# A change to a kernel

A Trainium2 kernel in raw Bass. Each change is traced through the code before it is run; then its result is given, and at the end why.

## The inputs

From the reference program:

~~~python
D_MODEL = 1024
BATCH = 1
SEQ = 256
DEPTH = 4
DEC_BATCH = 1
DEC_SEQ = 64
PAST_LEN = 128
CHUNK = 64
N_MIXERS = 3
N_A = (DEPTH + 2) // 3
N_B = (DEPTH + 1) // 3
N_C = DEPTH // 3
NORM_EPS = 1e-6
ROPE_THETA = 500000.0
Q_BLOCK = 128
A_HEADS = 16
A_HEAD_DIM = 64
A_KV_HEADS = 2
A_ROT = A_HEAD_DIM // 4
IDX_HEADS = 8
IDX_DIM = 64
IDX_ROT = IDX_DIM // 4
TOPK_MAX = 256
A_O_Q = A_HEADS * A_HEAD_DIM
A_O_K = A_O_Q + A_KV_HEADS * A_HEAD_DIM
A_O_V = A_O_K + A_KV_HEADS * A_HEAD_DIM
A_O_QI = A_O_V + IDX_HEADS * IDX_DIM
A_O_KI = A_O_QI + IDX_DIM
A_IN = A_O_KI + IDX_HEADS
B_HEAD_DIM = 64
B_HEADS = D_MODEL // B_HEAD_DIM
B_DECAY_LORA = 64
B_ICL_LORA = 64
B_GATE_LORA = 128
B_GN_EPS = 64e-5
C_HEADS = 16
C_NOPE = 64
C_ROPE = 32
C_V = 64
C_Q_RANK = 512
C_KV_RANK = 256
C_IN = C_Q_RANK + C_KV_RANK + C_ROPE
D_FF = 2816
CONV_W = 3
kernel_name = 'hybrid_dsa_rwkv7_mla_convffn_step'
F32 = jnp.float32
~~~

The reference program's inputs, by name, type and shape:

~~~text
x_prompt: float32 [1, 256, 1024]
x_sample: float32 [1, 64, 1024]
cache_a_k: float32 [2, 1, 128, 2, 64]
cache_a_v: float32 [2, 1, 128, 2, 64]
cache_a_idx: float32 [2, 1, 128, 64]
state_b_wkv: float32 [1, 1, 16, 64, 64]
state_b_shift: float32 [1, 1, 1024]
cache_c_latent: float32 [1, 1, 128, 256]
cache_c_rope: float32 [1, 1, 128, 32]
state_ffn_conv: float32 [4, 1, 2, 5632]
n_mix: float32 [4, 1024]
n_ffn: float32 [4, 1024]
n_final: float32 [1024]
a_w_in: float32 [2, 1024, 1864]
a_w_out: float32 [2, 1024, 1024]
b_mu: float32 [1, 6, 1024]
b_w_rkv: float32 [1, 3, 1024, 1024]
b_w0: float32 [1, 1024]
b_w1: float32 [1, 1024, 64]
b_w2: float32 [1, 64, 1024]
b_a0: float32 [1, 1024]
b_a1: float32 [1, 1024, 64]
b_a2: float32 [1, 64, 1024]
b_g1: float32 [1, 1024, 128]
b_g2: float32 [1, 128, 1024]
b_k_k: float32 [1, 1024]
b_k_a: float32 [1, 1024]
b_r_k: float32 [1, 16, 64]
b_ln_w: float32 [1, 1024]
b_ln_b: float32 [1, 1024]
b_w_out: float32 [1, 1024, 1024]
c_w_in: float32 [1, 1024, 800]
c_g_q: float32 [1, 512]
c_g_kv: float32 [1, 256]
c_w_uq: float32 [1, 512, 1536]
c_w_ukv: float32 [1, 256, 2048]
c_w_out: float32 [1, 1024, 1024]
f_w_up: float32 [4, 1024, 5632]
f_w_conv: float32 [4, 3, 5632]
f_b_conv: float32 [4, 5632]
f_w_down: float32 [4, 2816, 1024]
~~~

## The kernel

This version passes the check below. Parts that the changes do not touch are left out, as marked.

~~~python
from contextlib import ExitStack
import numpy as np
import concourse.bass as bass
from concourse import mybir
F32 = mybir.dt.float32
F32R = mybir.dt.float32r
ALU = mybir.AluOpType
ACT = mybir.ActivationFunctionType
D, KD = 1024, 8
SEQ, DEC, PAST = 256, 64, 128
T = DEC + SEQ
KEYS = PAST + T
# ... lines 13 to 16 left out
PAIRS = 8
EARLY = 3
# ... lines 19 to 27 left out
for _name, _rows in VECS:
    VOFF[_name] = _n
# ... lines 30 to 36 stand in the diff
COFF, _n = {}, 0
for _name, _w in CONSTS:
# ... lines 39 to 41 left out
def constants():
    c = np.zeros((128, NCONST), np.float32)
    def put(name, a):
        o, w = COFF[name]
        c[:a.shape[0], o:o + w] = a
# ... lines 47 to 51 left out
    def tables(rot):
        half = rot // 2
        inv = np.float32(500000.0) ** (-np.arange(half, dtype=np.float32) / np.float32(half))
        ang = (pos[:, None] * inv[None, :]).astype(np.float32)
        return np.cos(ang).T, np.sin(ang).T
    def rotate(rot, base, n, m):
        p = np.zeros((n, m), np.float32)
# ... lines 59 to 69 stand in the diff
    rot = rotate(32, (64,), 96, 96)
    placed = np.zeros((128, 96), np.float32)
    placed[96:128] = rot[64:96]
    put("place_rot", placed)
    cos, sin = tables(16)
# ... lines 75 to 86 stand in the diff
    in0 = np.arange(128)[None, :] < ((q // 64 + 1) * 64)[:, None]
    in1 = np.arange(256)[None, :] < (((q + 128) // 64 + 1) * 64)[:, None]
    put("valid0", np.where(in0, 0.0, INVALID))
    put("valid1", np.where(in1, 0.0, INVALID))
    put("off0", np.where(in0, 0.0, OFF))
# ... lines 92 to 98 left out
    put("mt_incl", (r <= s).astype(np.float32))
    put("eye", (r == s).astype(np.float32))
    keep = np.ones((128, T), np.float32)
    keep[:, ::CHUNK] = 0.0
    put("scan_keep", keep)
# ... lines 104 to 109 stand in the diff
        self.layer = None
def vec_rows(ap):
# ... lines 112 to 115 left out
def build(nc, i_, o_):
# ... lines 117 to 126 left out
    for layer in range(DEPTH):
# ... lines 128 to 164 left out
        for m, half in DOWN_ORDER:
# ... lines 166 to 175 left out
    with ExitStack() as ctx:
# ... lines 177 to 179 left out
        def size(shape):
            b = 4
            for x in shape[1:]:
                b *= x
            return -(-b // 64) * 64
# ... lines 185 to 188 left out
        def sem(name):
# ... lines 190 to 198 left out
        XH = sb("XH", [128, KD, T], F32R)
        XL = sb("XL", [128, KD, T], F32R)
# ... lines 201 to 205 left out
        rstd = sb("rstd", [128, T])
# ... lines 207 to 212 left out
            def take(name, shape, dt=F32):
                t = at(name, shape, dt, pos[0])
                pos[0] += size(shape)
                assert pos[0] <= limit, (name, pos[0], limit)
                return t
            return take
        def C(name, rows=128):
            o, w = COFF[name]
            return con[0:rows, o:o + w]
        def vcol(name, j):
            return V[:, VOFF[name] + j:VOFF[name] + j + 1]
        take = region(over)
        vrows = take("vrows", [128, VGROUPS, 128])
        xin = take("xin", [128, 3, D])
        take = region(over)
# ... lines 228 to 234 left out
        take = region(over)
        OH = take("OH", [128, KD, T], F32R)
        OL = take("OL", [128, KD, T], F32R)
        QT = take("QT", [128, 2, 2, T])
        LS2 = take("LS2", [128, 2, 960])
        negmax = take("negmax", [128, 3, 8])
        sums = take("sums", [128, 3, 8])
        rsum = take("rsum", [128, 3, 8])
# ... lines 243 to 249 stand in the diff
        KT = take("KT", [128, 2, KEYS])
        KIT = take("KIT", [128, KEYS])
        QIT = take("QIT", [128, 4, T])
        VTf = take("VTf", [128, T])
# ... lines 254 to 271 left out
        QD = take("QD", [128, PAIRS, T])
        cosr = take("cosr", [128, T])
        sinr = take("sinr", [128, T])
        take = region(attn_end)
        KC = take("KC", [96, 16, KEYS])
        VC = take("VC", [128, 4, D])
        KPE = take("KPE", [96, T])
        lato = take("lato", [128, 3, 256])
        ropeo = take("ropeo", [128, 3, 96])
        take = region(over)
        CQ = take("CQ", [128, 6, T])
# ... lines 283 to 287 left out
        take = region(over)
# ... lines 289 to 324 left out
        Z = [Z0, Z1]
# ... lines 326 to 330 left out
        take = region(over + 9 * size([128, KD, T]) + size([128, T]) + size([128, KD, 5]) + size([128, KD]) + size([128, 16]) + size([16, 128]))
        ysum, vsum, yroot, yinv = (take(nm, [128, KD]) for nm in ("ysum", "vsum", "yroot", "yinv"))
        psum = [ctx.enter_context(nc.psum_tensor(f"bank{b}", [128, 512], F32)) for b in range(8)]
        w_raw = [sem("w_raw0"), sem("w_raw1")]
        (w_hi, w_lo, mm_done, con_in, vec_in, x_in, cache_in, stored) = map(
            sem, "w_hi w_lo mm_done con_in vec_in x_in cache_in stored".split())
        (vt_ready, v_copied, xt_ready, x_done, sq_done, ssq_done, ms_done, rms_done, xn_done) = map(
            sem, "vt_ready v_copied xt_ready x_done sq_done ssq_done ms_done rms_done xn_done".split())
        (u_evac, c2_done, hist_done, ust_done, ffn_step, silu_done, g_done, ust_turned, ust_copied) = map(
            sem, "u_evac c2_done hist_done ust_done ffn_step silu_done g_done ust_turned ust_copied".split())
        (tile_evac, perm_done, cos_done, rope_done, turned, turned_in, rows_out, dots_done, relu_done, score_done,
         mask_done, mask_copied) = map(sem, ("tile_evac perm_done cos_done rope_done turned turned_in rows_out dots_done "
                                             "relu_done score_done mask_done mask_copied").split())
# ... lines 344 to 351 stand in the diff
                NORMS += [("cq", 4), ("ckv", 2)]
# ... lines 353 to 355 left out
        for layer in range(DEPTH):
# ... lines 357 to 376 left out
        for layer in range(DEPTH):
# ... lines 378 to 381 left out
        (mix_done, rkv_evac, lora_in, lora_mid, lora_act, lora_out, lora_evac, shift_set, shift_turned, shift_out) = map(
            sem, "mix_done rkv_evac lora_in lora_mid lora_act lora_out lora_evac shift_set shift_turned shift_out".split())
        (lw_done, cc_done, decay_done, lwp_done, prev_done, kk_raw, kk_sq, hs_done, hs_root, bonus_in, bonus_out, rec_ready) = map(
            sem, "lw_done cc_done decay_done lwp_done prev_done kk_raw kk_sq hs_done hs_root bonus_in bonus_out rec_ready".split())
        (state_in, rec_begun, rec_pe, rec_act, rec_dve, kb_done, p0_done, iqt_done, y_sq, y_var, y_root, y_normed, y_parts) = map(
            sem, "state_in rec_begun rec_pe rec_act rec_dve kb_done p0_done iqt_done y_sq y_var y_root y_normed y_parts".split())
        state_stored, gate_done = sem("state_stored"), sem("gate_done")
        (placed, cqn_done, lat_parts, mla_turned, mla_cached, kc_rope, latf_done) = map(
            sem, "placed cqn_done lat_parts mla_turned mla_cached kc_rope latf_done".split())
# ... lines 391 to 427 left out
        def over_pairs(name):
# ... lines 429 to 434 stand in the diff
        block = ctx.enter_context(nc.Block())
        @block.sync
        def _(sp):
# ... lines 438 to 452 left out
            while n < N:
                s = slabs[n]
                if s.kind == "up":
                    layer = s.layer
                    w = i_["f_w_up"][layer]
                    with sp.Fori(0, NF // 2) as i:
                        for j in range(2):
                            wait_free(i * 2 + (n + j))
                            dst = raw[(n + j) % 2][:, 0:2048].rearrange("p (k w) -> p k w", w=256)
                            for h in range(2):
                                src = w[:, bass.ds((i * 2 + j) * 128 + h * DFF, 128)].rearrange("(k p) n -> p k n", p=128)
                                sp.dma_start(dst[:, :, h * 128:h * 128 + 128], src).then_inc(w_raw[(n + j) % 2], 16)
# ... lines 465 to 474 left out
        A_ROPE = (0, 1, 3, 5, 6, 7, 8, 9, 10, 11, 12, 13, 14, 15, 16)
        R0, E0, Q0, ROWS_BEFORE = {}, {}, {}, {}
        r_, e_, q_, w_ = 0, 0, 0, 0
        for layer in range(DEPTH):
# ... lines 479 to 490 left out
        def _(pool):
            chain = Chain(pool, pool_c)
            stores = [0]
            def store(dst, src):
                pool.dma_start(dst, src).then_inc(stored, 16)
# ... lines 496 to 508 left out
            def squares(j, n_tiles=8):
                for k in range(n_tiles):
# ... lines 511 to 516 left out
                    else:
# ... lines 518 to 529 stand in the diff
                    "p (r h f) -> p r h f", r=2, h=2)
# ... lines 531 to 533 left out
                ins.then_inc(pads_set, 1)
                pool.wait_ge(rstd_done, norm_of[layer, "ffn"] + 1)
                def step(f, j, first):
# ... lines 537 to 540 left out
                    pool.wait_ge(u_raw, f + (F0 + 1))
# ... lines 542 to 558 left out
            def pool_rwkv(layer):
                s0 = first_slab[layer, "mix"]
                pool.wait_ge(mm_done, done_after[s0 + 11])
                for dst, src in ((L1[:, :, 0:64], i_["b_w1"][0].rearrange("(k p) n -> p k n", p=128)),
# ... lines 563 to 565 left out
                    pool.dma_start(dst, src).then_inc(lora_in, 16)
# ... lines 567 to 591 left out
                def state_out(name, src, s_):
                    dst = o_[name][0, 0].rearrange("(q e) i j -> e i q j", e=2)
                    for e in range(2):
                        pool.dma_start(dst[e], src[64 * e:64 * e + 64, :, :]).then_inc(s_, 16)
# ... lines 596 to 617 left out
            def pool_mla(layer):
                E, Rb, Q = E0[layer], R0[layer], Q0[layer]
                pool.wait_ge(x_done, 8 * xs_of[norm_of[layer, "mix"]] + 8)
                chain(pool.memset(cr[:, :], 0.0))
                pool.dma_start(cl[:, :], i_["cache_c_latent"][0, 0]).then_inc(cache_in, 16)
                pool.dma_start(cr[:, 64:96], i_["cache_c_rope"][0, 0]).then_inc(cache_in, 16)
# ... lines 624 to 630 stand in the diff
                pool.wait_ge(kc_rope, 1)
                for z, (c, n_) in enumerate(TILES):
# ... lines 633 to 645 stand in the diff
                    if inst:
                        pool.wait_ge(x_done, 8 * xs_of[norm_of[layer, "mix"]] + 8)
                    for dup in range(2):
                        for g in range(2):
                            pool.dma_start(ck[:, g, dup, :], i_["cache_a_k"][inst, 0, :, g, :]).then_inc(cache_in, 16)
# ... lines 651 to 660 stand in the diff
                            dst = [o_[q][inst, 0] for q in ("a_k_sample", "a_v_sample", "a_idx_sample")]
                        else:
                            dst = [o_[q][inst, 0, 128 * (z - 1):128 * z] for q in ("a_k_prompt", "a_v_prompt", "a_idx_prompt")]
                        store(dst[0].rearrange("p g d -> p (g d)"), Ko[0:n_, z, :])
# ... lines 665 to 675 stand in the diff
                    squares(norm_of[layer, "ffn"])
# ... lines 677 to 684 left out
            for z, (c, n_) in enumerate(TILES):
                pool.wait_ge(y_copied, KD)
# ... lines 687 to 690 left out
        def _(pe):
            ident, ones = C("ident"), C("ones")
# ... lines 693 to 697 left out
            def product(out, n, c0, xh, xl, m=128, start=True, stop=True, before=None):
                wh, wl = parts(n)
                kt = slabs[n].kt
                for k in range(kt):
                    if before:
                        before(k)
                    a, b = wh[:, k, c0:c0 + m], wl[:, k, c0:c0 + m]
                    pe.matmul(out, a, xh(k), start=(start and k == 0), stop=False)
                    pe.matmul(out, a, xl(k), start=False, stop=False)
                    last = pe.matmul(out, b, xh(k), start=False, stop=(stop and k == kt - 1))
                last.then_inc(mm_done, 1)
# ... lines 709 to 827 left out
            def dsa(layer):
                inst, s0, jn = layer // 3, first_slab[layer, "mix"], norm_of[layer, "mix"]
                E, Rb, Q = E0[layer], R0[layer], Q0[layer]
                slab_of = [0, 0, 0, 1, 1, 2, 2, 3, 3] + [4 + j // 2 for j in range(8)]
                col_of = [0, 128, 136, 0, 128, 0, 128, 0, 128] + [128 * (j % 2) for j in range(8)]
                def project(t):
# ... lines 834 to 856 stand in the diff
                turn(psum[3][:, 256:384], ci[:, :, :].rearrange("p u d -> p (u d)")).then_inc(turned, 1)
                pe.wait_ge(rope_done, Rb + 3)
                pe.wait_ge(rows_scaled, inst + 1)
# ... lines 860 to 866 left out
                pe.wait_ge(rope_done, Rb + 7)
                pe.wait_ge(turned_in, inst + 1)
                pe.wait_ge(rows_out, ROWS_BEFORE[layer] + 3)
                for h2 in range(4):
                    if h2 >= 2:
                        pe.wait_ge(relu_done, 8 * inst + 2 * h2 - 2)
                    rows = [slice(64 * e, 64 * e + 64) for e in range(2)]
# ... lines 874 to 876 left out
                    for e in range(2):
                        pe.matmul(psum[banks[e][0]][:, 128:384], QIT[rows[e], h2, 192:320], KIT[rows[e], 192:448], start=True, stop=True)
                    for e in range(2):
                        pe.matmul(psum[banks[e][1]][0:64, 0:192], QIT[rows[e], h2, 0:64], KIT[rows[e], 0:192], start=True, stop=True
                                  ).then_inc(dots_done, 1)
# ... lines 882 to 888 stand in the diff
                        pe.wait_ge(relu_done, 8 * inst + 8)
                    qk(Q + p, lambda e: QD[64 * e:64 * e + 64, p, :], lambda e: KT[64 * e:64 * e + 64, p // 4, :], 64)
                pair_qk(0)
                pair_qk(1)
                for p in range(PAIRS):
                    if p + EARLY < PAIRS:
                        project(9 + EARLY + p)
# ... lines 896 to 903 stand in the diff
            def pe_rwkv(layer):
                s0 = first_slab[layer, "mix"]
                pe.wait_ge(shift_set, 1)
                pe.transpose(psum[6][0:16, 0:128], sho[:, :], ident).then_inc(shift_turned, 1)
# ... lines 908 to 916 left out
                for a in range(3):
                    r_ = (slice(0, 64), slice(64, 128), slice(0, 128))[a]
                    c_ = (slice(0, 64), slice(64, 128), slice(128, 256))[a]
# ... lines 920 to 930 left out
                def head_sums(src, base_, wait, free):
                    for k in range(KD):
                        wait(k)
                        free(k)
                        pe.matmul(psum[k % 4][:, 0:T], C("headsum"), src[:, k, :], start=True, stop=True).then_inc(hs_done, 1)
# ... lines 936 to 1106 left out
            def pe_mla(layer):
                s0, jn = first_slab[layer, "mix"], norm_of[layer, "mix"]
                E, Rb, Q = E0[layer], R0[layer], Q0[layer]
# ... lines 1110 to 1118 left out
                pe.wait_ge(tile_evac, E + 7)
                kpe = qraw[:, Rb % 2, :]
                pe.matmul(psum[3][0:96, 0:T], C("place"), kpe, start=True, stop=True)
                pe.matmul(psum[1][0:96, 0:T], C("place_rot"), kpe, start=True, stop=True).then_inc(perm_done, 1)
# ... lines 1123 to 1130 left out
                pe.wait_ge(rope_done, Rb + 1)
                pe.wait_ge(rms_done, norm_of[layer, "ckv"] + 1)
                pe.wait_ge(mla_cached, 1)
                for z, (c, n_) in enumerate(TILES):
# ... lines 1135 to 1137 left out
                    turn(b[0:n_, 256:352], KPE[:, c:c + n_]).then_inc(rows_turned, 1)
                pe.wait_ge(lat_parts, 1)
                for j in range(2):
# ... lines 1141 to 1143 left out
                    for st, c in enumerate((0, 128, 192, 320)):
                        e_ = 7 + 12 * j + st
                        pe.wait_ge(tile_evac, E + e_ - 1)
# ... lines 1147 to 1153 left out
                    for h in range(8):
                        e_ = 11 + 12 * j + h
                        pe.wait_ge(tile_evac, E + e_ - 1)
                        product(psum[0 if e_ % 2 == 0 else 2][:, 0:KEYS], n, 128 * h, lambda k: LATH[:, k, :], lambda k: LATL[:, k, :])
# ... lines 1158 to 1175 stand in the diff
                        pe.wait_ge(kc_rope, 1)
                        pe.wait_ge(mla_cached, 1)
                        pe.wait_ge(rows_out, ROWS_BEFORE[layer] + 3)
                        pe.wait_ge(placed, 1)
                    qk(Q + p, lambda e: QT[0:96, p % 2, e, :], lambda e: KC[0:96, 2 * p + e, :], 96)
                pair_qk(0)
                for p in range(PAIRS):
                    if p + 2 < PAIRS:
                        project(2 * p + 4)
                    turn_probs(Q + p)
# ... lines 1186 to 1199 stand in the diff
                ffn(layer)
            for k in range(KD):
                pe.wait_ge(xn_done, XN[norm_final] + k + 1)
                if k >= 2:
                    pe.wait_ge(y_copied, k - 1)
                for z, (c, n_) in enumerate(TILES):
                    last = turn(psum[k % 2][0:n_, 128 * z:128 * z + 128], xn[:, k % 2, c:c + n_])
                last.then_inc(y_turned, 1)
        @block.scalar
        def _(act):
            chain = Chain(act, act_c)
            def split_hi(n, n_expr=None, raw_count=None):
                s_ = slabs[n]
                act.wait_ge(w_raw[n % 2], raw_after[n] if raw_count is None else raw_count)
# ... lines 1214 to 1235 left out
            for g in range(VGROUPS):
                n_ = min(128, NVEC - 128 * g)
                act.wait_ge(vt_ready, g + 1)
                act.copy(V[:, 128 * g:128 * g + n_], psum[2 + g % 2][:, 0:n_]).then_inc(v_copied, 1)
# ... lines 1240 to 1264 left out
            def ffn(layer):
# ... lines 1266 to 1323 left out
                act.copy(uout[0:88, :, :], psum[6][0:88, 0:256].rearrange("p (z q) -> p z q", z=2)).then_inc(ust_copied, 1)
# ... lines 1325 to 1334 left out
            def dsa(layer):
                inst, s0 = layer // 3, first_slab[layer, "mix"]
                E, Rb, Q = E0[layer], R0[layer], Q0[layer]
                firsts = {0: 0, 3: 1, 5: 2, 7: 3, 9: 4, 11: 5, 13: 6, 15: 7}
                done = done_after[s0 - 1] if s0 else 0
                def evac(t):
                    if t in firsts:
                        split_hi(s0 + firsts[t] + 1)
                    if t == 0:
                        root(norm_of[layer, "mix"])
                    act.wait_ge(mm_done, done + t + 1)
                    if t == 2:
                        dst = WIf[:, :]
                    elif t == 4:
                        dst = VTf[:, :]
# ... lines 1350 to 1359 stand in the diff
                    act.wait_ge(rows_turned, ROWS_BEFORE[layer] + z + 1)
                    b = psum[(6, 7, 4)[z]]
                    act.copy(Ko[0:n_, z, :], b[0:n_, 0:128])
                    act.copy(Vt[0:n_, z, :], b[0:n_, 128:256])
                    act.copy(KIo[0:n_, z, :], b[0:n_, 256:320])
                    act.copy(WI[0:n_, z, :], b[0:n_, 440:448]).then_inc(rows_out, 1)
# ... lines 1366 to 1384 left out
            def act_rwkv(layer):
                s0 = first_slab[layer, "mix"]
                act.wait_ge(shift_turned, 1)
                act.copy(shot[:, :], psum[6][0:16, 0:128]).then_inc(shift_out, 1)
                done = done_after[s0 - 1]
                for i in range(24):
# ... lines 1391 to 1393 left out
                    act.copy((R, K, VV)[i // 8][:, i % 8, :], psum[i % 4][:, 0:T]).then_inc(rkv_evac, 1)
                for a in range(3):
                    r_ = (slice(0, 64), slice(64, 128), slice(0, 128))[a]
# ... lines 1397 to 1416 left out
                def evac(name, c, dst):
                    act.wait_ge(rec_pe, PE_AT[name, c])
                    act.copy(dst[:, :, :], bank(name, c)).then_inc(rec_act, 1)
# ... lines 1420 to 1470 left out
            def act_mla(layer):
                s0 = first_slab[layer, "mix"]
                E, Rb, Q = E0[layer], R0[layer], Q0[layer]
                done = done_after[s0 - 1]
                nq, nkv = norm_of[layer, "cq"], norm_of[layer, "ckv"]
                def evac(e_, dst, rows, cols_, b):
                    act.wait_ge(mm_done, done + e_ + 1)
                    act.copy(dst, psum[b][0:rows, 0:cols_]).then_inc(tile_evac, 1)
                for t in range(7):
                    if t in (0, 2, 4):
                        split_hi(s0 + t // 2 + 1)
                    if t == 0:
# ... lines 1483 to 1489 stand in the diff
                root(nkv)
                for z, (c, n_) in enumerate(TILES):
                    act.wait_ge(rows_turned, ROWS_BEFORE[layer] + z + 1)
                    b = psum[(7, 6, 4)[z]]
                    act.copy(lato[0:n_, z, :], b[0:n_, 0:256])
                    act.copy(ropeo[0:n_, z, :], b[0:n_, 256:352]).then_inc(rows_out, 1)
                for j in range(2):
                    split_hi(s0 + 4 + j)
                    for st in range(4):
                        e_ = 7 + 12 * j + st
                        evac(e_, VC[:, st, 512 * j:512 * j + 512], 128, 512, 0 if e_ % 2 == 0 else 2)
                    for h in range(8):
                        e_ = 11 + 12 * j + h
# ... lines 1503 to 1511 stand in the diff
                    head(h)
                exps(Q)
# ... lines 1514 to 1526 left out
            for k in range(KD):
                act.wait_ge(y_turned, k + 1)
                c_ = slice(128 * k, 128 * k + 128)
                act.copy(xin[0:64, 0, c_], psum[k % 2][0:64, 0:128])
                act.copy(xin[:, 1:3, c_], psum[k % 2][:, 128:384].rearrange("p (z q) -> p z q", z=2)).then_inc(y_copied, 1)
        @block.vector
        def _(dve):
            chain = Chain(dve, dve_c)
            def split_lo(n, count=None):
                s_ = slabs[n]
                dve.wait_ge(w_hi, n + 1 if count is None else count)
# ... lines 1538 to 1540 left out
            def scale_of(j):
                dve.wait_ge(rms_done, j + 1)
                dve.reciprocal(rstd[:, :], rms[:, :]).then_inc(rstd_done, 1)
                dve.wait_ge(rstd_done, j + 1)
            def x_parts(j, k, c=None):
# ... lines 1546 to 1550 left out
                dve.tensor_scalar(xh, x, g_, None, ALU.mult).then_inc(xh_done, 1)
                dve.wait_ge(xh_done, c + (XN[j] + 1))
# ... lines 1553 to 1557 left out
            dve.wait_ge(v_copied, VGROUPS)
# ... lines 1559 to 1569 stand in the diff
                if q >= back:
                    dve.wait_ge(pt_turned, q - back + 1)
                src = [psum[3][:, 0:128], psum[3][:, 128:384], psum[4][:, 0:128], psum[4][:, 128:384], psum[5][:, 0:192]]
                for u, (a, b) in enumerate(UNITS):
                    ins = dve.tensor_tensor_reduce(LS(q)[:, a:b], src[u], masks[u], -scale, 3.0e38, ALU.add, ALU.min,
                                                   negmax[:, slot(q), u:u + 1])
                ins.then_inc(max_done, 1)
            def probs(q):
                dve.wait_ge(exp_done, q + 1)
                chain(dve.reciprocal(rsum[:, slot(q), 0:5], sums[:, slot(q), 0:5]))
                for u, (a, b) in enumerate(UNITS):
                    ins = dve.tensor_scalar(LS(q)[:, a:b], LS(q)[:, a:b], rsum[:, slot(q), u:u + 1], None, ALU.mult)
                ins.then_inc(prob_done, 1)
# ... lines 1583 to 1590 left out
            def mixer_out(layer):
                s0 = first_slab[layer, "out"]
                for m in range(KD):
# ... lines 1594 to 1596 left out
                    dve.tensor_tensor(xT[:, m, :], xT[:, m, :], psum[4 + m % 2][:, 0:T], ALU.add).then_inc(x_done, 1)
                    x_parts(norm_of[layer, "ffn"], m)
            def ffn(layer):
# ... lines 1600 to 1612 left out
                def step(f, j, n_later, hi_count, first):
# ... lines 1614 to 1618 left out
                    for tap in (1, 0):
                        w_ = VOFF["f_w_conv"] + (layer * 3 + tap) * 44
                        for h in range(2):
                            if tap == 0:
                                dve.wait_ge(ffn_step, (f + F0) * 6 + 1 + h)
                            dve.scalar_tensor_tensor(out=conv[:, j, h, :], in0=upad[:, j, h, tap:tap + TG],
                                                     scalar=V[:, bass.ds(f + (w_ + NF * h), 1)], in1=conv[:, j, h, :],
                                                     op0=ALU.mult, op1=ALU.add).then_inc(ffn_step, 1)
# ... lines 1627 to 1636 left out
                def down(m, k, hi_count, mm_count):
# ... lines 1638 to 1645 left out
                    dve.tensor_tensor(x[:, 64:T], x[:, 64:T], ps[:, 66:TG], ALU.add).then_inc(x_done, 1)
# ... lines 1647 to 1651 left out
                with dve.Fori(1, KD // 2 - 1) as i:
                    for j in range(2):
                        down(i * 2 + j, 2 + j, lambda half: i * 4 + (d0 + 2 * j + half + 2),
                             i * 4 + (done_after[d0 + 2 * j + 1]))
                for m in (KD - 2, KD - 1):
                    down(m, m, None, done_after[d0 + 2 * m + 1])
# ... lines 1658 to 1677 stand in the diff
                parts = ((0, 128, 0, 128), (1, 128, 128, 384), (2, 64, 384, 576))
# ... lines 1679 to 1695 left out
                for r in range(8):
# ... lines 1697 to 1699 left out
                    chain(ins)
                    for z, n_, a, b in live:
                        ins = dve.match_replace(SW[0:n_, a:b], top8[0:n_, z, :], SW[0:n_, a:b], REPLACED)
                    chain(ins)
# ... lines 1704 to 1710 stand in the diff
                dve.wait_ge(mask_copied, 16 * (inst + 1))
                masks = [MK[:, 0:128], MK[:, 128:384], MK[:, 0:128], MK[:, 128:384], MK[:, 384:576]]
                maxima(Q, masks, A_SCALE)
                maxima(Q + 1, masks, A_SCALE)
# ... lines 1715 to 1728 stand in the diff
                s0 = first_slab[layer, "mix"]
                j = norm_of[layer, "mix"]
                scale_of(j)
                for k in range(KD):
                    ins = dve.scalar_tensor_tensor(out=HN[:, k, :], in0=xT[:, k, :], scalar=gain(GAIN[j], k), in1=rstd[:, :],
# ... lines 1734 to 1745 left out
                for m, mu in enumerate((0, 2, 3)):
# ... lines 1747 to 1750 left out
                    dve.tensor_tensor(XL[:, :, :], MX[:, :, :], XH[:, :, :].bitcast(F32), ALU.subtract).then_inc(mix_done, 1)
# ... lines 1752 to 1813 left out
                def state_step(c):
                    b_, new = ready("z", c), Z[(c + 1) % 2]
# ... lines 1816 to 1841 left out
                def joint(c):
                    mask = con[:, COFF["mt_strict"][0]:COFF["mt_strict"][0] + 128].rearrange("p (o n) -> p o n", o=1).to_broadcast([128, 4, 128])
# ... lines 1844 to 1890 left out
            def dve_mla(layer):
                s0 = first_slab[layer, "mix"]
                E, Rb, Q = E0[layer], R0[layer], Q0[layer]
                split_lo(s0 + 1)
                scale_of(norm_of[layer, "mix"])
                for t in range(7):
                    dve.wait_ge(mm_done, done_after[s0 - 1] + t + 1)
                    dst = CQ[:, t, :] if t < 6 else qraw[:, Rb % 2, :]
# ... lines 1899 to 1905 stand in the diff
                dve.tensor_copy(KC[64:96, :, 0:PAST], crt).then_inc(mla_cached, 1)
                scale_of(norm_of[layer, "cq"])
                dve.wait_ge(mm_done, done_after[s0 + 2])
                for k in range(4):
# ... lines 1910 to 1913 left out
                    dve.tensor_tensor(XL[:, k, :], t, XH[:, k, :].bitcast(F32), ALU.subtract).then_inc(cqn_done, 1)
                scale_of(norm_of[layer, "ckv"])
                for k in range(2):
                    dve.scalar_tensor_tensor(out=LATF[:, k, PAST:KEYS], in0=CQ[:, 4 + k, :], scalar=vcol("c_g_kv", k), in1=rstd[:, :],
# ... lines 1918 to 1920 left out
                chain(dve.tensor_copy(LATH, LATF[:, :, :]))
# ... lines 1922 to 1937 stand in the diff
                    if p + 2 < PAIRS:
# ... lines 1939 to 1944 stand in the diff
                mixer_out(layer)
# ... lines 1946 to 1949 left out
            for k in range(KD):
                if k >= 2:
                    dve.wait_ge(y_turned, k - 1)
# ... lines 1953 to 1980 left out
~~~

## The check

Each version is built for the chip and then run in the instruction-level simulator with its race detector on. The run must end, and the outputs must be finite and agree with the reference within bounds. A version can fail by a data race, a semaphore race, a deadlock, NaN or inf, wrong values, a read of memory that it has not written, or a refusal by the build. The simulator fills memory that was never written with NaN and refuses most reads of bytes that still belong to an earlier tile. The race detector takes semaphore waits and drains, with what follows from them, as order. Queue order serves between TensorE's matmuls and transposes, except in the row-tile case below; on another engine it does not order a compute instruction's write after an earlier compute instruction's read, whatever the distance. It also counts as data races, when nothing orders them, two engines on one PSUM bank and 32-partition quadrant, reads included; two matmuls from different row tiles of one tiling mode into one bank and quadrant; and two Pool instructions in which different Q7 cores both read or both write the same 16 partitions, the cores being counted from each operand's start partition. A wait on an engine's compute instruction covers its earlier compute instructions. Most reads of SBUF or PSUM bytes last written under another tensor's name are refused, padding included.

## Change 1, to the kernel above

~~~diff
--- before.py
+++ after.py
@@ -30,7 +30,7 @@
     _n += _rows
 NVEC = _n
 VGROUPS = -(-NVEC // 128)
-CONSTS = [("ident", 128), ("ones", 128), ("headsum", 128), ("perm_a", 128), ("perm_c", 96), ("place", 96),
+CONSTS = [("ident", 128), ("ones", 128), ("headsum", 128), ("place", 96),
           ("place_rot", 96), ("cos_a", T), ("sin_a", T), ("cos_c", T), ("sin_c", T), ("valid0", 128),
           ("valid1", 256), ("off0", 128), ("off1", 256), ("m_diag", 64), ("mt_diag", 64), ("m_off", 64),
           ("mt_strict", 64), ("mt_incl", 64), ("eye", 64), ("scan_keep", T), ("zero", 192), ("eps", 3)]
@@ -59,11 +59,9 @@
         half = rot // 2
         for b in base:
             for i in range(half):
-                p[b + i + half, b + i] = -1.0
+                p[b + i + half, b + i] = 1.0
                 p[b + i, b + i + half] = 1.0
         return p
-    put("perm_a", rotate(16, (0, 64), 128, 128))
-    put("perm_c", rotate(32, (64,), 96, 96))
     place = np.zeros((128, 96), np.float32)
     place[96 + np.arange(32), 64 + np.arange(32)] = 1.0
     put("place", place)
@@ -75,12 +73,12 @@
     ca, sa = np.ones((128, T), np.float32), np.zeros((128, T), np.float32)
     for b in (0, 64):
         ca[b:b + 8], ca[b + 8:b + 16] = cos, cos
-        sa[b:b + 8], sa[b + 8:b + 16] = sin, sin
+        sa[b:b + 8], sa[b + 8:b + 16] = -sin, sin
     put("cos_a", ca)
     put("sin_a", sa)
     cos, sin = tables(32)
     cc, sc = np.ones((96, T), np.float32), np.zeros((96, T), np.float32)
-    cc[64:80], cc[80:96], sc[64:80], sc[80:96] = cos, cos, sin, sin
+    cc[64:80], cc[80:96], sc[64:80], sc[80:96] = cos, cos, -sin, sin
     put("cos_c", cc)
     put("sin_c", sc)
     q = np.arange(128)
@@ -104,6 +102,8 @@
     put("eps", np.broadcast_to(np.array([EPS, 64e-5, 0.0], np.float32), (128, 3)))
     return c
 DOWN_ORDER = [(0, 0), (1, 0), (0, 1), (1, 1)] + [(m, half) for m in range(2, KD) for half in range(2)]
+SWAP_A = list(range(8, 16)) + list(range(8)) + list(range(16, 32))
+SWAP_C = list(range(16, 32)) + list(range(16))
 class Slab:
     def __init__(self, kind, idx, kt, w, loads, chunks):
         self.kind, self.idx, self.kt, self.w, self.loads, self.chunks = kind, idx, kt, w, loads, chunks
@@ -243,7 +243,7 @@
         PT = take("PT", [128, 1024])
         qraw = take("qraw", [128, 2, T])
         qcos = take("qcos", [128, 2, T])
-        qsin = take("qsin", [128, T])
+        qsin = take("qsin", [128, 2, T])
         attn_end = over + 2 * size([128, KD, T]) + size([128, 2, 2, T]) + size([128, 2, 960]) + 3 * size([128, 3, 8]) + \
             size([128, 1024]) + 2 * size([128, 2, T]) + size([128, T])
         take = region(attn_end)
@@ -344,8 +344,8 @@
         (qk_done, max_done, exp_done, prob_done, pt_turned, pt_act, pt_dve, pv_done, oh_done, ol_done) = map(
             sem, "qk_done max_done exp_done prob_done pt_turned pt_act pt_dve pv_done oh_done ol_done".split())
         rows_turned = sem("rows_turned")
-        (dve_c, act_c, pool_c, pads_set, y_turned, y_copied, xh_done, rstd_done, u_raw, cosr_done, rows_scaled) = map(
-            sem, "dve_c act_c pool_c pads_set y_turned y_copied xh_done rstd_done u_raw cosr_done rows_scaled".split())
+        (swap_done, sin_done, dve_c, act_c, pool_c, pads_set, y_turned, y_copied, xh_done, rstd_done, u_raw, cosr_done, rows_scaled) = map(
+            sem, "swap_done sin_done dve_c act_c pool_c pads_set y_turned y_copied xh_done rstd_done u_raw cosr_done rows_scaled".split())
         NORMS = [("in", 8)]
         for layer in range(DEPTH):
             if layer % 3 == 2:
@@ -429,6 +429,8 @@
             return C(name).rearrange("p (o n) -> p o n", o=1).to_broadcast([128, PAIRS, CHUNK])
         def over_rows(t):
             return t.rearrange("p (q o) -> p q o", o=1).to_broadcast([128, PAIRS, CHUNK])
+        def q_bank(t):
+            return t % 2 if t >= 9 else 2 * (t % 2)
         DOT_BANKS = ((0, 1), (2, 7), (3, 5), (4, 6))
         vec_loads = [0]
         STORES_AT = {}
@@ -518,12 +520,20 @@
                         pool.wait_ge(ssq_done, c - 1)
                         pool.tensor_tensor(ssq[:, :], ssq[:, :], sq[:, (c - 1) % 2, :], ALU.add).then_inc(ssq_done, 1)
             squares(0)
-            def rope_cos(q, t_count, table, rows=128):
-                table = C(table, rows) if isinstance(table, str) else table
+            def rope(q, t_count, cos, sin, dst, rows=128):
                 pool.wait_ge(tile_evac, t_count)
                 if q >= 2:
                     pool.wait_ge(rope_done, q - 1)
-                pool.tensor_tensor(qcos[0:rows, q % 2, :], qraw[0:rows, q % 2, :], table, ALU.mult).then_inc(cos_done, 1)
+                c_, s_ = qcos[0:rows, q % 2, :], qsin[0:rows, q % 2, :]
+                pool.tensor_tensor(c_, qraw[0:rows, q % 2, :], cos, ALU.mult).then_inc(cos_done, 1)
+                pool.wait_ge(swap_done, q + 1)
+                sines = pool.tensor_tensor(s_, s_, sin, ALU.mult)
+                if dst is None:
+                    sines.then_inc(sin_done, 1)
+                else:
+                    chain(sines)
+                    pool.wait_ge(cos_done, q + 1)
+                    pool.tensor_tensor(dst, c_, s_, ALU.add).then_inc(rope_done, 1)
             def ffn(layer):
                 F0 = NF * layer
                 st = V[:, VOFF["state_ffn_conv"] + layer * 88:VOFF["state_ffn_conv"] + layer * 88 + 88].rearrange(
@@ -624,7 +634,8 @@
                 squares(norm_of[layer, "cq"], 4)
                 squares(norm_of[layer, "ckv"], 2)
                 pool.wait_ge(placed, 1)
-                rope_cos(Rb, E + 7, "cos_c", 96)
+                pool.wait_ge(tile_evac, E + 7)
+                pool.tensor_tensor(qcos[0:96, Rb % 2, :], qraw[0:96, Rb % 2, :], C("cos_c", 96), ALU.mult).then_inc(cos_done, 1)
                 pool.wait_ge(rope_done, Rb + 1)
                 kpe = KPE[64:96, :].rearrange("p (o n) -> p o n", o=1).to_broadcast([32, 16, T])
                 pool.tensor_copy(KC[64:96, :, PAST:KEYS], kpe).then_inc(kc_rope, 1)
@@ -633,13 +644,8 @@
                     pool.wait_ge(rows_out, ROWS_BEFORE[layer] + z + 1)
                     for name, src in (("c_lat", lato[0:n_, z, :]), ("c_rope", ropeo[0:n_, z, 64:96])):
                         store(o_[name + "_sample"][0, 0] if z == 0 else o_[name + "_prompt"][0, 0, 128 * (z - 1):128 * z], src)
-                for h in range(4):
-                    rope_cos(Rb + 1 + h, E + 31 + h + 1, "cos_c", 96)
-                for p in range(PAIRS):
-                    if p + 2 < PAIRS:
-                        rope_cos(Rb + 5 + 2 * p, E + 35 + 2 * p + 1, "cos_c", 96)
-                    if p + 2 < PAIRS:
-                        rope_cos(Rb + 6 + 2 * p, E + 36 + 2 * p + 1, "cos_c", 96)
+                for h in range(16):
+                    rope(Rb + 1 + h, E + 31 + h + 1, C("cos_c", 96), C("sin_c", 96), None, 96)
             for layer in range(DEPTH):
                 mixer, inst = layer % 3, layer // 3
                 if mixer == 0:
@@ -651,10 +657,13 @@
                         pool.dma_start(ci[:, dup, :], i_["cache_a_idx"][inst, 0]).then_inc(cache_in, 16)
                     pool.dma_start(Vc[:, :], i_["cache_a_v"][inst, 0].rearrange("p g d -> p (g d)")).then_inc(cache_in, 16)
                     pool.wait_ge(rstd_done, norm_of[layer, "mix"] + 1)
-                    pool.tensor_tensor(cosr[:, :], C("cos_a"), rstd[:, :], ALU.mult).then_inc(cosr_done, 1)
+                    pool.tensor_tensor(cosr[:, :], C("cos_a"), rstd[:, :], ALU.mult)
+                    pool.tensor_tensor(sinr[:, :], C("sin_a"), rstd[:, :], ALU.mult).then_inc(cosr_done, 1)
                     pool.wait_ge(cosr_done, inst + 1)
+                    new = slice(PAST, KEYS)
+                    dsts = [KT[:, 0, new], KT[:, 1, new], KIT[:, new], QIT[:, 0, :], QIT[:, 1, :], QIT[:, 2, :], QIT[:, 3, :]]
                     for r_, t_ in enumerate(A_ROPE[:9 - 2]):
-                        rope_cos(R0[layer] + r_, E0[layer] + t_ + 1, cosr[:, :])
+                        rope(R0[layer] + r_, E0[layer] + t_ + 1, cosr[:, :], sinr[:, :], dsts[r_])
                     for z, (c, n_) in enumerate(TILES):
                         pool.wait_ge(rows_out, ROWS_BEFORE[layer] + z + 1)
                         if z == 0:
@@ -665,11 +674,11 @@
                         store(dst[1].rearrange("p g d -> p (g d)"), Vt[0:n_, z, :])
                         store(dst[2], KIo[0:n_, z, :])
                     for p in range(EARLY):
-                        rope_cos(R0[layer] + 7 + p, E0[layer] + 9 + p + 1, cosr[:, :])
+                        rope(R0[layer] + 7 + p, E0[layer] + 9 + p + 1, cosr[:, :], sinr[:, :], QD[:, p, :])
                     pool.wait_ge(mask_done, inst + 1)
                     pool.dma_start(MK[64:128, 384:576], MK[0:64, 384:576]).then_inc(mask_copied, 16)
                     for p in range(EARLY, PAIRS):
-                        rope_cos(R0[layer] + 7 + p, E0[layer] + 9 + p + 1, cosr[:, :])
+                        rope(R0[layer] + 7 + p, E0[layer] + 9 + p + 1, cosr[:, :], sinr[:, :], QD[:, p, :])
                     squares(norm_of[layer, "ffn"])
                 elif mixer == 1:
                     pool_rwkv(layer)
@@ -834,23 +843,13 @@
                     n = s0 + slab_of[t]
                     ready(n)
                     if t >= 2:
-                        pe.wait_ge(tile_evac, E + t - 1 + (t >= 9))
-                    product(psum[0 if t >= 9 or t % 2 == 0 else 2][:, 0:T], n, col_of[t], lambda k: XH[:, k, :],
+                        pe.wait_ge(tile_evac, E + t - 1)
+                    product(psum[q_bank(t)][:, 0:T], n, col_of[t], lambda k: XH[:, k, :],
                             lambda k: XL[:, k, :], before=x_ready(jn) if t == 0 else None)
                     if t == 0:
                         mean_square(jn)
-                def perm(r):
-                    pe.wait_ge(tile_evac, E + A_ROPE[r] + 1)
-                    if r:
-                        pe.wait_ge(rope_done, Rb + r)
-                    pe.matmul(psum[1][:, 0:T], C("perm_a"), qraw[:, (Rb + r) % 2, :], start=True, stop=True).then_inc(perm_done, 1)
-                r = 0
                 for t in range(9):
                     project(t)
-                    if t >= 1 and t - 1 in A_ROPE:
-                        perm(r)
-                        r += 1
-                perm(r)
                 pe.wait_ge(cache_in, 16 * CACHE_LOADS[layer])
                 for g in range(2):
                     turn(psum[3][:, 128 * g:128 * g + 128], ck[:, g, :, :].rearrange("p u d -> p (u d)"))
@@ -882,7 +881,6 @@
                 pe.wait_ge(relu_done, 8 * inst + 6)
                 for p in range(EARLY):
                     project(9 + p)
-                    perm(7 + p)
                 def pair_qk(p):
                     pe.wait_ge(rope_done, Rb + 8 + p)
                     if p == 0:
@@ -896,8 +894,6 @@
                     turn_probs(Q + p)
                     if p + 2 < PAIRS:
                         pair_qk(p + 2)
-                    if p + EARLY < PAIRS:
-                        perm(7 + EARLY + p)
                     g = slice(64 * (p // 4), 64 * (p // 4) + 64)
                     values(Q + p, lambda e: (Vc[:, g], Vt[0:64, 0, g], Vt[:, 1, g], Vt[:, 2, g]))
                 mixer_out(layer, lambda k: OH[:, k, :], lambda k: OL[:, k, :], lambda: pe.wait_ge(ol_done, Q + PAIRS))
@@ -1158,18 +1154,12 @@
                 def project(h):
                     n = s0 + 5 + h // 4
                     ready(n)
-                    pe.wait_ge(tile_evac, E + 31 + h)
+                    pe.wait_ge(tile_evac, E + 31 + max(h - 1, 0))
                     if h == 0:
                         pe.wait_ge(cqn_done, 4)
-                    product(psum[0][0:96, 0:T], n, 96 * (h % 4), lambda k: XH[:, k, :], lambda k: XL[:, k, :], m=96)
-                def perm(h):
-                    pe.wait_ge(tile_evac, E + 31 + h + 1)
-                    pe.wait_ge(rope_done, Rb + 1 + h)
-                    pe.matmul(psum[1][0:96, 0:T], C("perm_c", 96), qraw[0:96, (Rb + 1 + h) % 2, :], start=True, stop=True
-                              ).then_inc(perm_done, 1)
+                    product(psum[h % 2][0:96, 0:T], n, 96 * (h % 4), lambda k: XH[:, k, :], lambda k: XL[:, k, :], m=96)
                 for h in range(4):
                     project(h)
-                    perm(h)
                 def pair_qk(p):
                     pe.wait_ge(rope_done, Rb + 1 + 2 * p + 2)
                     if p == 0:
@@ -1186,14 +1176,11 @@
                     if p + 1 < PAIRS:
                         pair_qk(p + 1)
                     if p + 2 < PAIRS:
-                        perm(2 * p + 4)
                         project(2 * p + 5)
                     def vals(e):
                         c = slice(64 * (2 * p + e), 64 * (2 * p + e) + 64)
                         return VC[:, 0, c], VC[0:64, 1, c], VC[:, 2, c], VC[:, 3, c]
                     values(Q + p, vals)
-                    if p + 2 < PAIRS:
-                        perm(2 * p + 5)
                 mixer_out(layer, lambda k: OH[:, k, :], lambda k: OL[:, k, :], lambda: pe.wait_ge(ol_done, Q + PAIRS))
             for layer in range(DEPTH):
                 (dsa, pe_rwkv, pe_mla)[layer % 3](layer)
@@ -1350,10 +1337,10 @@
                     else:
                         r = Rb + A_ROPE.index(t)
                         if r >= 2:
-                            act.wait_ge(perm_done, r - 1)
+                            act.wait_ge(swap_done, r - 1)
                             act.wait_ge(cos_done, r - 1)
                         dst = qraw[:, r % 2, :]
-                    act.copy(dst, psum[0 if t >= 9 or t % 2 == 0 else 2][:, 0:T]).then_inc(tile_evac, 1)
+                    act.copy(dst, psum[q_bank(t)][:, 0:T]).then_inc(tile_evac, 1)
                 for t in range(9):
                     evac(t)
                 for z, (c, n_) in enumerate(TILES):
@@ -1483,7 +1470,7 @@
                         root(norm_of[layer, "mix"])
                     if t < 6:
                         square(nq if t < 4 else nkv, t if t < 4 else t - 4, CQ[:, t, :], lambda: act.wait_ge(tile_evac, E + t + 1))
-                act.wait_ge(perm_done, Rb + 1)
+                act.wait_ge(perm_done, 1)
                 act.copy(qraw[0:96, Rb % 2, :], psum[3][0:96, 0:T]).then_inc(placed, 1)
                 root(nq)
                 act.wait_ge(cqn_done, 1)
@@ -1503,9 +1490,9 @@
                         evac(e_, KC[0:64, 8 * j + h, :], 64, KEYS, 0 if e_ % 2 == 0 else 2)
                 def head(h):
                     r = Rb + 1 + h
-                    act.wait_ge(perm_done, r - 1)
+                    act.wait_ge(swap_done, r - 1)
                     act.wait_ge(cos_done, r - 1)
-                    evac(31 + h, qraw[0:96, r % 2, :], 96, T, 0)
+                    evac(31 + h, qraw[0:96, r % 2, :], 96, T, h % 2)
                     if h % 4 == 0:
                         split_hi(s0 + 6 + h // 4)
                 for h in range(4):
@@ -1559,11 +1546,11 @@
             dve.wait_ge(con_in, 16)
             for k in range(KD):
                 x_parts(0, k)
-            def rope(q, dst, rows=128):
-                dve.wait_ge(perm_done, q + 1)
-                chain(dve.tensor_tensor(qsin[0:rows, :], psum[1][0:rows, 0:T], sinr[:, :] if rows == 128 else C("sin_c", rows), ALU.mult))
-                dve.wait_ge(cos_done, q + 1)
-                dve.tensor_tensor(dst, qcos[0:rows, q % 2, :], qsin[0:rows, :], ALU.add).then_inc(rope_done, 1)
+            def swap(q, t_count, mask, rows=128):
+                dve.wait_ge(tile_evac, t_count)
+                if q >= 2:
+                    dve.wait_ge(rope_done, q - 1)
+                dve.stream_shuffle(qsin[0:rows, q % 2, :], qraw[0:rows, q % 2, :], mask).then_inc(swap_done, 1)
             def maxima(q, masks, scale):
                 dve.wait_ge(qk_done, q + 1)
                 back = 2 if PAIRS <= q < 2 * PAIRS else 3
@@ -1658,20 +1645,17 @@
             def dsa(layer):
                 inst, s0 = layer // 3, first_slab[layer, "mix"]
                 E, Rb, Q = E0[layer], R0[layer], Q0[layer]
-                new = slice(PAST, KEYS)
-                dsts = [KT[:, 0, new], KT[:, 1, new], KIT[:, new], QIT[:, 0, :], QIT[:, 1, :], QIT[:, 2, :], QIT[:, 3, :]]
                 lo_at = {0: 1, 2: 2, 3: 3, 5: 4}
                 for r in range(7):
                     if r in lo_at:
                         split_lo(s0 + lo_at[r])
                     if r == 0:
                         scale_of(norm_of[layer, "mix"])
-                        chain(dve.tensor_tensor(sinr[:, :], C("sin_a"), rstd[:, :], ALU.mult))
                     if r == 4:
                         dve.wait_ge(tile_evac, E + 5)
                         dve.tensor_tensor(WIf[:, :], WIf[:, :], rstd[:, :], ALU.mult)
                         dve.tensor_tensor(VTf[:, :], VTf[:, :], rstd[:, :], ALU.mult).then_inc(rows_scaled, 1)
-                    rope(Rb + r, dsts[r])
+                    swap(Rb + r, E + A_ROPE[r] + 1, SWAP_A)
                 dve.wait_ge(turned, inst + 1)
                 dve.tensor_copy(KT[:, :, 0:PAST], psum[3][:, 0:256].rearrange("p (g n) -> p g n", g=2))
                 dve.tensor_copy(KIT[:, 0:PAST], psum[3][:, 256:384]).then_inc(turned_in, 1)
@@ -1704,7 +1688,7 @@
                     if r % 2 == 0 and r < EARLY:
                         split_lo(s0 + 5 + r // 2)
                     if r < EARLY:
-                        rope(Rb + 7 + r, QD[:, r, :])
+                        swap(Rb + 7 + r, E + 10 + r, SWAP_A)
                 dve.tensor_scalar(MK[:, 0:384], SW[:, 0:384], -3.0e38, OFF, ALU.is_gt, ALU.mult)
                 dve.tensor_scalar(MK[0:64, 384:576], SW[0:64, 384:576], -3.0e38, OFF, ALU.is_gt, ALU.mult).then_inc(mask_done, 1)
                 dve.wait_ge(mask_done, inst + 1)
@@ -1715,14 +1699,14 @@
                 probs(Q)
                 for p in range(PAIRS):
                     pt_copy(Q + p)
+                    if p + 1 < PAIRS:
+                        probs(Q + p + 1)
+                    if p + EARLY < PAIRS:
+                        swap(Rb + 7 + EARLY + p, E + 10 + EARLY + p, SWAP_A)
                     if p + 2 < PAIRS:
                         maxima(Q + p + 2, masks, A_SCALE)
-                    if p + EARLY < PAIRS:
-                        rope(Rb + 7 + EARLY + p, QD[:, EARLY + p, :])
                     if (p + EARLY) % 2 == 0 and p + EARLY < PAIRS:
                         split_lo(s0 + 5 + (p + EARLY) // 2)
-                    if p + 1 < PAIRS:
-                        probs(Q + p + 1)
                     out_lo(Q + p, p)
                 mixer_out(layer)
             def dve_rwkv(layer):
@@ -1899,7 +1883,11 @@
                     dve.tensor_tensor(dst, psum[0 if t % 2 == 0 else 2][:, 0:T], rstd[:, :], ALU.mult).then_inc(tile_evac, 1)
                     if t in (1, 3):
                         split_lo(s0 + 2 + t // 2)
-                rope(Rb, KPE[:, :], 96)
+                dve.wait_ge(perm_done, 1)
+                dve.tensor_tensor(qsin[0:96, Rb % 2, :], psum[1][0:96, 0:T], C("sin_c", 96), ALU.mult).then_inc(swap_done, 1)
+                dve.wait_ge(swap_done, Rb + 1)
+                dve.wait_ge(cos_done, Rb + 1)
+                dve.tensor_tensor(KPE[:, :], qcos[0:96, Rb % 2, :], qsin[0:96, Rb % 2, :], ALU.add).then_inc(rope_done, 1)
                 dve.wait_ge(mla_turned, 1)
                 dve.tensor_copy(LATF[:, :, 0:PAST], psum[6][:, 0:256].rearrange("p (k n) -> p k n", k=2))
                 crt = psum[6][64:96, 256:384].rearrange("p (o n) -> p o n", o=1).to_broadcast([32, 16, PAST])
@@ -1922,16 +1910,27 @@
                 dve.tensor_tensor(LATL, LATF[:, :, :], LATH.bitcast(F32), ALU.subtract).then_inc(lat_parts, 1)
                 split_lo(s0 + 4)
                 split_lo(s0 + 5)
+                def turned(h):
+                    q = Rb + 1 + h
+                    dve.wait_ge(sin_done, h + 1)
+                    dve.wait_ge(cos_done, q + 1)
+                    dve.tensor_tensor(QT[0:96, (h // 2) % 2, h % 2, :], qcos[0:96, q % 2, :], qsin[0:96, q % 2, :], ALU.add
+                                      ).then_inc(rope_done, 1)
                 def head(h):
-                    rope(Rb + 1 + h, QT[0:96, (h // 2) % 2, h % 2, :], 96)
+                    swap(Rb + 1 + h, E + 31 + h + 1, SWAP_C, 96)
                     if h % 4 == 0:
                         split_lo(s0 + 6 + h // 4)
                 for h in range(4):
                     head(h)
+                    if h:
+                        turned(h - 1)
                 masks = [C("off0"), C("off1"), C("off0"), C("off1"), C("zero")]
                 maxima(Q, masks, C_SCALE)
+                turned(3)
                 probs(Q)
                 for p in range(PAIRS):
+                    if p and p + 1 < PAIRS:
+                        turned(2 * p + 3)
                     pt_copy(Q + p)
                     if p + 1 < PAIRS:
                         maxima(Q + p + 1, masks, C_SCALE)
@@ -1939,6 +1938,8 @@
                         head(2 * p + 4)
                     if p + 1 < PAIRS:
                         probs(Q + p + 1)
+                    if p + 2 < PAIRS:
+                        turned(2 * p + 4)
                     out_lo(Q + p, p)
                     if p + 2 < PAIRS:
                         head(2 * p + 5)
~~~

### Trace

1. The hunks in order.
- CONSTS drops `perm_a` and `perm_c`. `rotate` writes +1 twice. `sin_a` and `sin_c` get `-sin` in the first half.
- `SWAP_A` and `SWAP_C` are new 32-entry shuffle masks.
- `qsin` goes from `[128, T]` to `[128, 2, T]`. The `attn_end` lines stand as context, unaltered.
- Semaphores `swap_done` and `sin_done` are new, and so is `q_bank`.
- Pool: `rope_cos` becomes `rope` (cosine, sine in place, add). `sinr` moves to Pool, and `dsts` moves there too.
- PE: the `perm` matmuls go. Projections use `q_bank(t)` or `h % 2`, with a looser `tile_evac` wait.
- ACT: evacuation waits on `swap_done` instead of `perm_done`.
- DVE: `rope` becomes `swap` (a stream shuffle from `qraw` to `qsin`). The MLA layer gets `turned`, and the pair loops are reordered.

2. Constants and signs. The old matrix gave out[b+i] = -x[b+i+half] and out[b+i+half] = x[b+i], times +sin. The new swap gives plain exchanged values, times -sin in the first half and +sin in the second. For base 0, `SWAP_A` maps 0..7 to 8..15 and back, and 16..31 to themselves. It also acts in the quadrants at 32 and 96, where `sa` is 0, so those products are zero. `SWAP_C` exchanges 16 and 16; rows 64..95 are a single quadrant, and `sc` is 0 on rows 0..63. `place_rot` uses the same unsigned `rotate`, with `sin_c` signed. The values agree.

3. Operand legality. The shuffle reads `qraw` and writes `qsin`, both in SBUF and float32, from partition 0, with 32-entry masks. The Trainium skill calls the block a 32-way permute and gives no limit that 128 or 96 rows in SBUF would break. Pool's operands are all SBUF (`qcos`, `qsin`, `cosr`, `sinr`), so the rule that GpSimd cannot touch PSUM is kept.

4. Space for the larger `qsin`. With T = 64 + 256 = 320, one row of T takes 1280 bytes, already a multiple of 64. The takes from `over` run: `OH`, `OL`, `QT`, `LS2`, `negmax`, `sums`, `rsum`, `PT`, `qraw`, `qcos`, `qsin`. The unaltered end is
`size([128, 1024]) + 2 * size([128, 2, T]) + size([128, T])`
after the earlier terms. The two `[128, 2, T]` terms cover `qraw` and `qcos`; the last term gives `qsin` 1280 bytes. `qsin` now takes 2560. So `attn_end` is the address of `qsin[:, 1, :]`.

5. What stands at `attn_end`? `take = region(attn_end)` is followed by `KT = take("KT", [128, 2, KEYS])`, with KEYS = 448, 1792 bytes per group. The 1280 bytes of `qsin[:, 1, :]` are therefore `KT[:, 0, 0:320]`. A second `region(attn_end)` places `KC` there too, so in the MLA layer the same bytes are `KC[:, 0, 0:320]`. The only printed assertion in `take` tests the limit, and regions overlap by design, so nothing printed refuses this. The question is whether the live uses meet.

6. Layer 0, inst 0, E = 0, Rb = 0, q = 0. DVE runs `swap(0, 1, SWAP_A)`, which writes `qsin[:, 0, :]` and takes `swap_done` to 1. Pool, after `cosr_done`, waits `tile_evac` 1, multiplies into `qcos[:, 0, :]`, waits `swap_done` 1, multiplies the sines in place, and adds into `dsts[0] = KT[:, 0, 128:448]`.

7. q = 1. DVE runs `swap(1, 2, SWAP_A)`. Its only wait is `tile_evac` 2, because `if q >= 2` is false. It writes `qsin[:, 1, :]`, which is `KT[:, 0, 0:320]`. It shares columns 128..319 of `KT[:, 0]` with Pool's add of q = 0.
Does anything order the two writes? Pool's add waits `swap_done` 1 and `cos_done` 1, not the second swap. DVE's second swap waits on ACT's evacuation of t = 1, which for r = 1 waits only for `mm_done`, since `if r >= 2` is false. PE's `project(1)` has no `tile_evac` wait, as `t >= 2` fails. No path runs from Pool's `rope_done` to this swap, nor from the swap to Pool's add. Two engines write the same bytes unordered: a data race on every schedule.

8. Could another class be met earlier? After rstd, DVE can shuffle q = 0 and q = 1 at once, while Pool still has `cosr`, `sinr`, the cosine and the sine before its add. So the add most likely lands second and is itself the racing access. A read of `qsin[:, 1, :]` last written under the name `KT` comes at Pool's sine of q = 1, after that add. Later, q = 3 shuffles over finished `KT[:, 0]`, so the values would be wrong as well. Both follow the race.

9. Remaining places. Buffer reuse: `swap` for q >= 2 waits `rope_done` q - 1, which covers Pool's reads of slot q % 2. ACT's reload of `qraw` waits `swap_done` and `cos_done` r - 1, covering both readers. PSUM: `project(t)` with `tile_evac` E + t - 1 covers the evacuation of t - 2, the last user of that bank in either alternation. `project(9)` reuses bank 1 after dots, behind `relu_done` 8 * inst + 6; the lines that pair those banks with the relu are left out.

10. Progress. Pool's early ropes need swaps that DVE issues before `mask_done`, and Pool waits `mask_done` only after the EARLY ropes. Swap q = Rb + 10 needs `rope_done` Rb + 9, given by the second early rope. No cycle appears. In the MLA layer, `turned(h - 1)` follows `head(h)`, and `head(h)` waits for the rope of h - 2, already issued. That closes too.

11. Weighing. The arithmetic, operands and waits hold, but `qsin[:, 1, :]` lies on `KT`, and its first write is unordered with Pool's first write of `KT`. That is certain and comes in the first layer. The foreign-name read and the spoilt keys come after it. The forecast is a data race.

Verdict before the run: it fails with a data race (chance of passing: 3 in 100).

### Result

The version failed with a data race.

~~~text
RaceCondition: Single-core race (core 0)
WRITE(KT_86) without proper synchronization with prior op WRITE(qsin_85) which is DVE instruction #29, but this WRITE is only synchronized with DVE instructions through #28.
Prior Instruction I-12755 : DVE StreamShuffle wait:S[tile_evac]>=2 out=[dt.float32@qsin_85_set+320:[[640, 128], [1, 320]]] in=[dt.float32@qraw_83_set+320:[[640, 128], [1, 320]]] mask=(8, 9, 10, 11, 12, 13, 14, 15, 0, 1, 2, 3, 4, 5, 6, 7, 16, 17, 18, 19, 20, 21, 22, 23, 24, 25, 26, 27, 28, 29, 30, 31)  update:S[swap_done]++1
Current Instruction I-772 :  PL TensorTensor wait:S[cos_done]>=1 out=[dt.float32@KT_86_set+128:[[896, 128], [1, 320]]] in=[dt.float32@qcos_84_set:[[640, 128], [1, 320]], dt.float32@qsin_85_set:[[640, 128], [1, 320]]] op=AluOpType.add  update:S[rope_done]++1
~~~

## Trying a fix

Steps 4 to 7 found this fault. The prior write is `StreamShuffle` into `qsin_85` at +320, DVE instruction #29 behind `tile_evac` 2; the current one is Pool's `KT_86` add at +128, synchronized only through #28. `attn_end` must count two `qsin` rows, giving each tensor its own bytes.

~~~diff
--- before.py
+++ after.py
@@ -246,5 +246,5 @@
         qsin = take("qsin", [128, 2, T])
         attn_end = over + 2 * size([128, KD, T]) + size([128, 2, 2, T]) + size([128, 2, 960]) + 3 * size([128, 3, 8]) + \
-            size([128, 1024]) + 2 * size([128, 2, T]) + size([128, T])
+            size([128, 1024]) + 3 * size([128, 2, T])
         take = region(attn_end)
         KT = take("KT", [128, 2, KEYS])
~~~

The sum now matches the takes through `qsin`, so `KT` and `KC` start behind its second row, and both `region(attn_end)` layouts follow. The risk is space: they end 1280 bytes later, while dropping 224 constant columns likely gives 896 back. The MLA takes end at `over` + 96000, against an unprinted limit. Slot reuse by `swap_done`, `cos_done`, `sin_done` and `rope_done` closes on paper, though left-out loops could hide another fault. A pass is more likely than not. Chance of passing: 82 in 100.

The patched version passed the check.

The pass confirms the patch: `KT` and `KC` now start behind both `qsin` rows, and the moved layout meets no refusal in the build or the simulator. The patched version was not run on a chip. It cures the fault by space alone, adds no wait and keeps the whole change; it gives up 1280 bytes per partition. The forecast's 896 bytes given back were a guess at left-out lines. No other printed end offset counts `qsin`.

## Why change 1 failed

The deciding rule is the check's: two engines' writes to the same bytes need a wait between them; the overlap comes from the code's byte sum. Before the change `qsin` was `[128, T]`, and the last term of `attn_end` covered exactly that, so the keys lay clear.

A chip would be harmed: the later odd shuffles, such as q = 3, overwrite finished keys whatever the timing. Not run.

The trace in hindsight. Steps 4, 5 and 7 hold and decided it: the byte sum, the shared address, and the missing order between the second swap and Pool's first add.

One sentence of step 10 is too wide: `turned(h - 1)` follows `head(h)` only in the opening loop, for h from 1 to 3; from h = 4 on it comes before `head(h)`, as `turned(3)` stands before `head(4)` and `turned(4)` before `head(5)`. The conclusion holds, since `head(h)` needs only the rope of h - 2, which is issued earlier in every case.

The pass of the patched version settles, for the check, the doubts closed in steps 2, 3, 9 and 10: the signs, the shuffle on 128 and 96 rows, the bank reuse and the progress of the waits. Step 9 rested in part on left-out lines for the dots banks; the pass shows no race there in the simulator. The spoilt keys and foreign-name read of step 8 come from the same overlap, which the patched layout lacks.

To carry over. When a change enlarges a buffer in a hand-laid region, recompute in bytes every separately written end offset that counts it, and see which buffer starts there.
